# A change to a kernel

A Trainium2 kernel in Tile. Each change is traced through the code before it is run; then its result is given, and at the end why.

## The inputs

From the reference program:

~~~python
D_MODEL = 1024
BATCH = 1
SEQ = 256
DEPTH = 2
HEAD_DIM = 64
NSA_HEADS = 8
NSA_KV_GROUPS = 2
NSA_HPG = NSA_HEADS // NSA_KV_GROUPS
MOBA_HEADS = 8
CMP_STRIDE = 16
CMP_LEN = 2 * CMP_STRIDE
CMP_HIDDEN = 128
SEL_BLOCK = 64
SEL_TOPK = 16
WINDOW = 512
MOBA_BLOCK = 256
MOBA_TOPK = 3
Q_CHUNK = 128
ROPE_THETA = 10000.0
D_FF = -(-8 * D_MODEL // (3 * 256)) * 256
NEG = -1e30
FORCE_SCORE = 1e4
NSA_QW = NSA_HEADS * HEAD_DIM
NSA_KVW = NSA_KV_GROUPS * HEAD_DIM
NSA_GATEW = NSA_HEADS * 3
MOBA_W = MOBA_HEADS * HEAD_DIM
BRANCH_GATEW = 2 * D_MODEL
IN_SPLITS = (NSA_QW, NSA_KVW, NSA_KVW, NSA_KVW, NSA_KVW, NSA_KVW, NSA_KVW, NSA_GATEW, MOBA_W, MOBA_W, MOBA_W, BRANCH_GATEW)
IN_COLS = NSA_QW + 6 * NSA_KVW + NSA_GATEW + 3 * MOBA_W + BRANCH_GATEW
kernel_name = "nsa_moba_gated_hybrid_trunk"
_drawn_inputs = setup_inputs
def setup_inputs(seed: int = 0) -> dict:
    key = jax.random.key(seed)
    ks = jax.random.split(key, 24)
    def nrm(k, shape, s):
        return jax.random.normal(k, shape, jnp.float32) * s
    L, D, DH = DEPTH, D_MODEL, HEAD_DIM
    positions = (jnp.arange(SEQ, dtype=jnp.int32)[None, :] +
                 jax.random.randint(ks[2], (BATCH, 1), 0, 1024, dtype=jnp.int32)).astype(jnp.int32)
    return {
        "x": nrm(ks[0], (BATCH, SEQ, D), 1.0),
        "c": nrm(ks[1], (BATCH, D), 1.0),
        "positions": positions,
        "w_ada": nrm(ks[3], (L, D, 6 * D), 0.5 * D ** -0.5),
        "b_ada": nrm(ks[4], (L, 6 * D), 0.02),
        "norm_mix": 1.0 + nrm(ks[5], (L, D), 0.02),
        "norm_ffn": 1.0 + nrm(ks[6], (L, D), 0.02),
        "w_in": nrm(ks[7], (L, D, IN_COLS), D ** -0.5),
        "nsa_q_gain": 1.0 + nrm(ks[8], (L, DH), 0.02),
        "nsa_k_gain": 1.0 + nrm(ks[9], (L, DH), 0.02),
        "nsa_cmp_pe": nrm(ks[10], (L, CMP_LEN, DH), 0.1),
        "nsa_cmp_k_w1": nrm(ks[11], (L, CMP_LEN * DH, CMP_HIDDEN), (CMP_LEN * DH) ** -0.5),
        "nsa_cmp_k_w2": nrm(ks[12], (L, CMP_HIDDEN, DH), CMP_HIDDEN ** -0.5),
        "nsa_cmp_v_w1": nrm(ks[13], (L, CMP_LEN * DH, CMP_HIDDEN), (CMP_LEN * DH) ** -0.5),
        "nsa_cmp_v_w2": nrm(ks[14], (L, CMP_HIDDEN, DH), CMP_HIDDEN ** -0.5),
        "moba_q_gain": 1.0 + nrm(ks[15], (L, DH), 0.02),
        "moba_k_gain": 1.0 + nrm(ks[16], (L, DH), 0.02),
        "w_up_nsa": nrm(ks[17], (L, NSA_QW, D), NSA_QW ** -0.5),
        "w_up_moba": nrm(ks[18], (L, MOBA_W, D), MOBA_W ** -0.5),
        "w_out": nrm(ks[19], (L, D, D), D ** -0.5),
        "w_ffn_in": nrm(ks[20], (L, D, 2 * D_FF), D ** -0.5),
        "w_ffn_out": nrm(ks[21], (L, D_FF, D), D_FF ** -0.5),
    }
def setup_inputs(seed=0):
    import zlib
    import numpy as np
    out = dict(_drawn_inputs(seed))
    spreads = {}
    factors = {'norm_mix': 8.0,
     'norm_ffn': 6.443,
     'nsa_q_gain': 8.0,
     'nsa_k_gain': 8.0,
     'nsa_cmp_pe': 8.0,
     'moba_q_gain': 8.0,
     'moba_k_gain': 8.0}
    for name, (base, spread) in spreads.items():
        noise = np.random.default_rng([zlib.crc32(name.encode()), seed]).standard_normal(out[name].shape)
        drawn = base * np.exp(spread * noise) if base else spread * noise
        out[name] = __import__('jax').numpy.asarray(drawn.astype(out[name].dtype))
    for name, factor in factors.items():
        out[name] = (out[name] * factor).astype(out[name].dtype)
    return out
~~~

## The kernel

This version passes the check below. Parts that the changes do not touch are left out, as marked.

~~~python
import random
from collections import deque
import concourse.bass as bass
import concourse.tile as tile
from concourse import mybir
from concourse.masks import make_identity
F32 = mybir.dt.float32
F32R = mybir.dt.float32r
BF16 = mybir.dt.bfloat16
I32 = mybir.dt.int32
AF = mybir.ActivationFunctionType
ALU = mybir.AluOpType
AX = mybir.AxisListType
PSUM = bass.MemoryType.PSUM
P = 128
NEG = -1e30
EPS = 1e-6
# ... lines 18 to 43 left out
        self.kind, self.view, self.slot, self.name, self.dt = kind, view, kind.slots[0], name, dt
# ... lines 45 to 56 left out
        self.before, self.ops = {}, []
class Ref:
    def __init__(self, val, fn, part=None):
        self.val, self.fn, self.part = val, fn, part
# ... lines 61 to 67 left out
    def rearrange(self, *s, **k):
        return self._do(lambda a: a.rearrange(*s, **k))
    def bitcast(self, dt):
        return self._do(lambda a: a.bitcast(dt))
    def to_broadcast(self, s):
        return self._do(lambda a: a.to_broadcast(s))
    def of(self, part):
        return self if part is None else Ref(self.val, self.fn, (self.part or ()) + (part,))
def AP(x):
    return x.ap() if isinstance(x, Ref) else x
# ... lines 78 to 82 left out
class Op:
    def __init__(self, no, alts, key):
# ... lines 85 to 89 left out
        self.func, self.loads, self.forms, self.paced, self.then, self.loose = None, None, None, False, None, False
# ... lines 91 to 93 left out
OVER = {"PE": 0.0, "DVE": 0.08, "ACT": 0.1, "POOL": 0.0, "SP": 0.0, "Q": 0.0}
LAT = {"PE": 0.24, "DVE": 0.09, "ACT": 0.09, "POOL": 0.2, "SP": 0.0, "Q": 0.0}
TABLES = ((AF.Exp, AF.Tanh), (AF.Sin,), (AF.Silu, AF.Sin, AF.Tanh), (AF.Ln,))
SETS = {"exp_and_others": (AF.Exp, AF.Tanh), "silu_and_others": (AF.Silu, AF.Sin, AF.Tanh),
        "natural_log_exp_and_others": (AF.Ln, AF.Exp)}
SIZE = {F32: 4, F32R: 4, BF16: 2, I32: 4}
class Program:
# ... lines 101 to 106 left out
    FLAT, STICK = (P, P), 20.0
    filler, zeros = None, None
    BIAS = {"DVE": 0.8, "POOL": 0.5}
# ... lines 110 to 112 left out
    def slots(self, kind, aps, cells=None, psum=False):
        self.kinds[kind] = Kind([Slot(a, cells[i] if cells else [Cell()]) for i, a in enumerate(aps)], psum)
    def val(self, kind, view=lambda a: a, dt=None, spare=False):
        k = self.kinds[kind]
        v = Val(k, view, kind, dt)
        v.spare = spare
        k.queue.append(v)
        self.allvals.append(v)
        return Ref(v, lambda a: a)
# ... lines 122 to 207 left out
    def order(self):
# ... lines 209 to 216 left out
        for v in self.allvals:
            if v.ops:
                v.left, v.end, v.placed = v.ops, 0.0, False
                v.kind.queue.append(v)
# ... lines 221 to 226 left out
        dma = 0.0
        ready = [op for op in self.ops if not npred[op.no]]
        out = []
        eps = {"PE": 0.08, "DVE": 0.05, "ACT": 0.05, "POOL": 0.05, "SP": 0.0, "Q": 0.0}
# ... lines 231 to 234 left out
        def place(op):
            t = 0.0
            picks = []
            for v in op.acc:
                if not v.placed and v not in op.new:
                    parked.setdefault(id(v), []).append(op)
                    aside.add(op)
# ... lines 242 to 245 left out
            for v in op.new:
                k = v.kind
                i = taken.get(id(k), 0)
                taken[id(k)] = i + 1
                if k.queue[i] is not v:
                    if i == 0:
                        parked.setdefault(id(v), []).append(op)
                        aside.add(op)
# ... lines 254 to 273 left out
        while left:
# ... lines 275 to 280 left out
            for op in ready:
                if "SP" in op.alts and not op.loose and op.no != loads[0] and (
                        op.paced or self.ops[loads[0]].stage == "lead"):
# ... lines 284 to 328 left out
            for v, s in zip(op.new, picks):
                v.kind.queue.popleft()
                v.slot, v.placed = s, True
                ready += parked.pop(id(v), ())
                if v.kind.queue:
                    ready += parked.pop(id(v.kind.queue[0]), ())
# ... lines 335 to 351 left out
            if op.bytes:
                free[e] = t + c
                if e == "SP":
                    rate, rest = (412e3, 1.75) if op.stage == "lead" else (self.RATE, self.REST)
                    dma = max(dma, t + c + 0.1) + op.bytes / rate
                    end = dma + rest
# ... lines 358 to 370 left out
            if e == "SP":
                issued.add(op.no)
# ... lines 373 to 384 left out
    def fill(self, t0, t1):
# ... lines 386 to 388 left out
        t0 = max(t0, self.ended[z.first.no] + LAT["DVE"])
# ... lines 390 to 396 left out
        op = Op(-1, {"PE": (n * cost, [lambda: self.nc.tensor.matmul(
            bank.rearrange("p (a b) -> p a b", b=P), AP(zs), AP(zs)[:, None, :].to_broadcast([P, 4, P]),
# ... lines 399 to 417 left out
    def replay(self, steps, seed):
        rng = random.Random(seed)
        free = dict.fromkeys(LAT, 0.7)
        start, end, by = [], [], []
        dma, table, form, gaps = 0.0, (), self.FLAT, []
        for i, (e, op, c, deps) in enumerate(steps):
# ... lines 424 to 445 left out
            by.append(who)
            free[e] = t + c - OVER[e]
            if e == "SP":
# ... lines 449 to 453 left out
                dma = max(dma, t + c + 0.1) + op.bytes / 412e3 + pause
                end.append(dma + 1.9)
# ... lines 456 to 458 left out
        for gap, i in gaps:
            n = 0
            while i >= 0 and n < 14:
                no = steps[i][1].no
                to[no] = max(to.get(no, 0.0), min(gap, 3.0))
                j, n = by[i], n + 1
# ... lines 465 to 491 left out
class Engines:
# ... lines 493 to 495 left out
    def raw(self, eng, cost, fn, reads, writes):
        self.p.op({eng: (cost, [fn])}, reads, writes)
    @staticmethod
    def _psum(*rs):
        return any(isinstance(r, Ref) and r.val.kind.psum for r in rs)
    def _vec(self, engs, n, two, fn, reads, writes, psum=False, extra=0.0):
        alts = {}
        for e in engs:
            if e == "DVE":
                per = n if (two or psum) else n / 2
                alts[e] = (0.155 + per / 960 + extra, [lambda: fn(self.nc.vector)])
            else:
                alts[e] = (0.5 + n * (2.7e-3 if two else 2.0e-3) + extra, [lambda: fn(self.nc.gpsimd)])
        self.p.op(alts, reads, writes)
    def tt(self, out, a, b, op, engs=("DVE",), late=(), extra=0.0):
        self._vec(engs, cols(out), True, lambda v: v.tensor_tensor(AP(out), AP(a), AP(b), op=op),
                  [a, b, *late], [out], extra=extra)
    def stt(self, out, a, s, b, op0, op1, accum=None):
        kw = {} if accum is None else {"accum_out": accum}
        n = cols(out)
        self._vec(("DVE",), n, True,
                  lambda v: v.scalar_tensor_tensor(AP(out), AP(a), AP(s), AP(b), op0=op0, op1=op1,
                                                   **{k: AP(x) for k, x in kw.items()}),
                  [a, s, b], [out] + list(kw.values()))
    def ttr(self, out, a, b, op0, op1, init, accum, scale=1.0):
        self._vec(("DVE",), cols(out), True,
                  lambda v: v.tensor_tensor_reduce(AP(out), AP(a), AP(b), AP(scale), AP(init), op0, op1, AP(accum)),
                  [a, b, init, scale], [out, accum])
    def ts(self, out, a, s1, s2, op0, op1=None, engs=("DVE",)):
        kw = {} if op1 is None else {"op1": op1}
        self._vec(engs, cols(out), False,
                  lambda v: v.tensor_scalar(AP(out), AP(a), AP(s1), AP(s2), op0=op0, **kw),
                  [a, s1, s2], [out], psum=self._psum(a),
                  extra=0.12 if self._psum(a) and isinstance(s1, Ref) else 0.0)
    def copy(self, out, a, engs=("DVE",)):
        self._vec(engs, cols(out), False, lambda v: v.tensor_copy(AP(out), AP(a)), [a], [out], psum=self._psum(a))
    def reduce(self, out, a, op, negate=False):
        kw = {"negate": True} if negate else {}
        self._vec(("DVE",), cols(a), True, lambda v: v.tensor_reduce(AP(out), AP(a), op=op, axis=AX.X, **kw),
                  [a], [out])
    def recip(self, out, a):
        self._vec(("DVE",), cols(out), True, lambda v: v.reciprocal(AP(out), AP(a)), [a], [out])
    def act(self, out, a, func, scale=None, bias=None, accum=None, late=()):
        kw, reads = {}, [a]
        c = (0.17 if self._psum(a) else 0.215) + cols(out) / 1200
        if scale is not None:
            kw["scale"] = scale
            reads.append(scale)
            c += 0.08 if isinstance(scale, Ref) else 0.0
        if bias is not None:
            kw["bias"] = bias
            reads.append(bias)
            c += 0.08
        writes = [out]
        if accum is not None:
            kw["accum_out"] = accum
            writes.append(accum)
            c += 0.1
        op = self.p.op({"ACT": (c, [lambda: self.nc.scalar.activation(AP(out), AP(a), func,
                                                                      **{k: AP(x) for k, x in kw.items()})])},
                       reads + list(late), writes)
        if any(func in x for x in TABLES):
            op.func = func
            if self.table is not None and func in self.table.loads:
                op.preds[self.table.no] = self.table
            self.funcs.append(op)
# ... lines 562 to 568 left out
    def evac(self, out, a):
        n = cols(out)
        self.p.op({"ACT": (0.17 + n / 1200, [lambda: self.nc.scalar.activation(AP(out), AP(a), AF.Copy)]),
                   "DVE": (0.155 + n / 960, [lambda: self.nc.vector.tensor_copy(AP(out), AP(a))])}, [a], [out])
    def mm(self, out, lhsT, rhs, start, stop, cost=None):
        if cost is None:
            n = cols(rhs)
            full = str(AP(lhsT).dtype) == str(F32)
            cost = (4 * n / 2400 + 0.006) if full else n / 2400 + 0.0135
        op = self.p.op({"PE": (cost, [lambda: self.nc.tensor.matmul(AP(out), AP(lhsT), AP(rhs), start=start,
                                                                    stop=stop)])}, [lhsT, rhs], [out])
        self.formed(op, AP(lhsT).shape[0], AP(out).shape[0])
# ... lines 581 to 584 left out
    def term(self, out, lhsT, rhs, first):
# ... lines 586 to 590 left out
        def go():
            v.gone += 1
            self.nc.tensor.matmul(AP(out), AP(lhsT), AP(rhs), start=first, stop=v.gone == v.terms)
        n = cols(rhs)
        full = str(AP(lhsT).dtype) == str(F32)
        cost = (4 * n / 2400 + 0.006) if full else n / 2400 + 0.0135
        self.formed(self.p.op({"PE": (cost, [go])}, [lhsT, rhs], [out], term=s), P, P)
    def tr(self, out, a, ident):
        op = self.p.op({"PE": (0.109, [lambda: self.nc.tensor.transpose(AP(out), AP(a), AP(ident))])}, [a, ident], [out])
        self.formed(op, AP(a).shape[0], P)
    def dma(self, out, src, q="SP", least=60000):
        o = AP(out)
        n = SIZE[o.dtype]
        for d in o.shape:
            n *= d
        n = max(n, least)
        eng = {"SP": self.nc.sync, "ACT": self.nc.scalar}[q]
        return self.p.op({q: (0.43 if q == "SP" else 0.15, [lambda: eng.dma_start(AP(out), AP(src))])},
                         [src], [out], nbytes=n)
# ... lines 610 to 623 left out
def trunk_kernel(tc, pools, A):
    nc = tc.nc
    cp, ps, dr = pools
    L = A["w_in"].shape[0]
    D = A["x"].shape[-1]
    S = A["x"].shape[-2]
    DH = 64
    NT = S // P
    KD = D // P
    DFF = A["w_ffn_out"].shape[1]
    KF = DFF // P
    x_in = A["x"].rearrange("b s d -> (b s) d")
    out = A["out"].rearrange("b s d -> (b s) d")
    R = Program(nc)
    E_ = Engines(R)
    tt, stt, ttr, ts, act, evac, mm, tr, dma = (E_.tt, E_.stt, E_.ttr, E_.ts, E_.act, E_.evac, E_.mm, E_.tr, E_.dma)
    def tiles(kind, n, shape, dt=F32):
        R.slots(kind, [cp.tile(list(shape), dt, name=f"{kind}{i}", tag=f"{kind}{i}") for i in range(n)])
    def const(name, shape, dt=F32):
        tiles(name, 1, shape, dt)
        return R.val(name)
    banks = [ps.tile([P, 512], F32, name=f"bank{i}", tag=f"bank{i}") for i in range(8)]
    bc = [[Cell()] for _ in range(8)]
    R.filler = [(c[0], b) for c, b in zip(bc, banks)]
    for kind, ids in (("acc", (0, 1, 2)), ("s", (3, 4)), ("y", (5,)), ("t", (6, 7)), ("n", (0, 1, 2, 3, 4, 5))):
        R.slots(kind, [banks[i] for i in ids], [bc[i] for i in ids], psum=True)
# ... lines 650 to 652 left out
    def arena(kind, ids, spare=(), inturn=False):
        def fresh(i):
            return lambda dt: cp.tile([P, 2048], dt, name=f"{kind}{i}", tag=f"big{i}")
        R.kinds[kind] = Kind([Slot(first, [big[i]], fresh(i), i in spare) for i in ids], inturn=inturn)
    arena("raw", (0, 1, 2, 11), (11,))
    arena("lraw", (0, 1, 2, 17))
    arena("hi", (3, 4, 5, 15, 12), (15, 12))
    arena("lo", (6, 7, 8, 16, 13), (16, 13))
    arena("hp", (9, 10))
    arena("hd", (11,))
# ... lines 663 to 668 stand in the diff
    tiles("aw", 3, [P, 1024])
    tiles("gbc", 1, [P, 1024])
    tiles("grow", 1, [8, P])
    R.slots("gd", [dr.tile([8, P], F32, name="gd0", tag="gd0")])
    tiles("tmp", 6, [P, 512])
    tiles("at", 3, [P, 512])
# ... lines 675 to 677 left out
    tiles("w2", 2, [P, DH])
# ... lines 679 to 682 left out
        if tag not in R.kinds:
            tiles(tag, bufs, [P, n])
        return R.val(tag)
    def v3(t, b):
        return t.rearrange("p (a b) -> p a b", b=b)
    ident = const("ident", [P, P])
# ... lines 689 to 695 stand in the diff
    vecs = const("vecs", [P, NV + 35])
    rows = const("rows", [P, 256 * L])
    posi = vecs.of("pos")[:, NV:NV + 3].bitcast(I32)
    inv = vecs.of("inv")[:, NV + 3:NV + 35]
    gvec = [rows.of("g")[:, 256 * l:256 * (l + 1)] for l in range(L)]
    normT = vecs.of("norm")[:, :2 * L * KD].rearrange("p (a l k) -> p a l k", a=2, l=L)
    bT = vecs.of("b")[:, 2 * L * KD:8 * L * KD].rearrange("p (l s k) -> p l s k", l=L, s=6)
    peT = vecs.of("pe")[:, 8 * L * KD:NV].rearrange("p (l j) -> p l j", l=L)
    sincos = const("sincos", [P, 2, 3, 32])
    nsin = const("nsin", [P, 3, 2, 32])
    maskf = const("maskf", [P, 2 * P])
    zb = R.zeros = const("zb", [P, P], BF16)
    maskc = const("maskc", [P, NT, 256], BF16)
    rowv = const("rowv", [P, 1])
    hk = const("hk", [P, 64])
    hv = const("hv", [P, 128])
    kbd_tok = const("kbd_tok", [64, 128])
    vbd = [const(f"vbd{u}", [P, 128]) for u in range(2)]
    kbd = const("kbd", [P, 64])
    def pool_memset(v, val, eng="POOL"):
        e = {"POOL": nc.gpsimd, "DVE": nc.vector}[eng]
        E_.raw(eng, 0.2, lambda: e.memset(AP(v), val), [], [v])
    ada, mods = {}, {}
    def ada_tiles(l):
        if l not in ada:
            r, mod = {}, {}
            for nm, kind in (("m", 0), ("f", 3)):
                v = const(f"mod_{nm}{l}", [P, 2, KD])
                mod[kind] = v
                r["sh_" + nm] = v[:, 0]
# ... lines 726 to 734 stand in the diff
            b, nv = bT[:, :, kind], normT[:, a]
            stt(b, b, 1.0, nv, ALU.add, ALU.mult)
            ts(b, b, 2.0, None, ALU.mult)
# ... lines 738 to 744 stand in the diff
            if nm in ("m", "f"):
                kind = {"m": 0, "f": 3}[nm]
                for k in range(KD):
# ... lines 748 to 753 stand in the diff
            kind = {"g_m": 2, "g_f": 5}[nm]
            gcol = small(KD, "gcol", 2)
# ... lines 756 to 761 stand in the diff
    ada_due = [0.0]
    def modulation(l, nm):
        while nm + "_done" not in ada.get(l, {}):
            next(ada_it)
        return ada[l]["A_" + nm], ada[l]["sh_" + nm]
    def gate(l, nm):
        while nm + "_col" not in ada.get(l, {}):
            next(ada_it)
        gcol = ada[l][nm + "_col"]
        row, gd, bt = R.val("grow"), R.val("gd"), R.val("t")
        was, R.boost = R.boost, 300.0
        tr(bt[:KD, :P], gcol, ident)
        evac(row, bt[:KD, :P])
        dma(gd, row, least=0).loose = True
        g = ada[l][nm] = R.val("gbc")
        dma(g, gd.rearrange("k p -> (k p)")[None, :].to_broadcast([P, D]), least=0).loose = True
        R.boost = was
# ... lines 779 to 786 left out
    def split_unit(raw, kt, n, spare=False):
# ... lines 788 to 790 left out
        raw = raw[:, :w]
        with R.ahead():
            act(hi, raw, AF.Copy)
            tt(lo, raw, hi.bitcast(F32), ALU.subtract)
# ... lines 795 to 798 left out
    def load_unit(src, kt, n, whole=False, spare=False):
        raw = R.val("raw", spare=spare)
        if len(src.shape) == 3:
            for j in range(2):
                dma(raw.of(j)[:, :kt * n].rearrange("p (k j n) -> p k j n", k=kt, j=2)[:, :, j],
                    src[:, j].rearrange("(k p) n -> p k n", p=P))
        else:
            dma(raw[:, :kt * n].rearrange("p (k n) -> p k n", k=kt), src.rearrange("(k p) n -> p k n", p=P))
        ada_pace(PACE[0])
        if whole:
            u = Unit()
            u.whole, u.kt, u.n = raw[:, :kt * n].rearrange("p (k n) -> p k n", k=kt), kt, n
            return u
        return split_unit(raw, kt, n, spare)
    def mm3(o, xs, wh, wl, first):
        xh, xl = xs[:2]
        E_.term(o, xh, wh, first)
        E_.term(o, xh, wl, False)
        E_.term(o, xl, wh, False)
    def part(o, xs, u, k0, first):
        for k in range(u.kt):
            if u.whole is not None:
                E_.term(o[:, :u.n], xs[k0 + k][2], u.whole[:, k], first and k == 0)
                continue
            mm3(o[:, :u.n], xs[k0 + k], u.hi[:, k], u.lo[:, k], first and k == 0)
    def split_into(hi, lo, src, scale=None):
        if scale is None:
            act(hi, src, AF.Copy)
            tt(lo, src, hi.bitcast(F32), ALU.subtract)
        else:
            act(hi, src, AF.Copy, scale=scale)
            stt(lo, src, scale, hi.bitcast(F32), ALU.mult, ALU.subtract)
        return [(hi[:, j * P:(j + 1) * P], lo[:, j * P:(j + 1) * P]) for j in range(4)]
    def quarter(v, i, *path):
# ... lines 833 to 843 stand in the diff
        s2 = small(2, "ssx2")
        b, r = small(1, "ssx"), small(1, "rx")
        for i in range(2):
            xi, si, xo = x[t].of(i)[:, i * 512:(i + 1) * 512], s2.of(i)[:, i:i + 1], xr[i]
            R.op({"ACT": (0.84, [(lambda o, a, b: lambda: nc.scalar.activation(AP(o), AP(a), AF.Square, accum_out=AP(b)))
                                 (xo, xi, si)]),
                  "DVE": (0.77, [(lambda o, a, b: lambda: nc.vector.scalar_tensor_tensor(
                      AP(o), AP(a), 1.0, AP(a), op0=ALU.mult, op1=ALU.mult, accum_out=AP(b)))(xo, xi, si)])},
                 [xi], [xo, si])
            if i == 0:
                ts(b, si, 1.0 / D, EPS, ALU.mult, ALU.add)
        s1 = s2.of(1)[:, 1:2]
        if log:
            act(r, s1, AF.Ln, scale=1.0 / D, bias=b)
            act(r, r, AF.Exp, scale=-0.5)
        else:
            ts(r, s1, 1.0 / D, b, ALU.mult, ALU.add)
            E_.raw("POOL", 0.75, lambda: nc.gpsimd.tensor_tensor(AP(r), AP(r), AP(mhalf), op=ALU.pow), [r, mhalf], [r])
        return xr, r
    def table_soon(name):
        R.boost = 1000.0
        E_.preload(name)
        R.boost = 0.0
    def h_norm(t, log=True):
        xr, r = h_rstd(t, log)
        for i in range(2):
            xi, xo = x[t].of(i)[:, i * 512:(i + 1) * 512], xr[i]
            R.op({"ACT": (0.72, [(lambda o, a: lambda: nc.scalar.activation(AP(o), AP(a), AF.Copy, scale=AP(r)))(xo, xi)]),
                  "DVE": (0.45, [(lambda o, a: lambda: nc.vector.tensor_scalar(AP(o), AP(a), AP(r), None, op0=ALU.mult))
# ... lines 873 to 886 left out
    def h_chain_(t, Am, SHm):
        R.stage = R.stage[:1] + "h"
# ... lines 889 to 891 left out
        for half in range(2):
# ... lines 893 to 896 left out
            if half == 0 and t == 0:
                for k in range(4):
# ... lines 899 to 901 left out
                    act(u, i, AF.Identity, scale=Am[:, k:k + 1], bias=SHm[:, k:k + 1])
                    ts(d, i, Am[:, k:k + 1], SHm[:, k:k + 1], ALU.mult, ALU.add)
                    tt(v, d, u.bitcast(F32), ALU.subtract)
                    res.append((u, v))
                continue
            for k in range(4):
                kk = half * 4 + k
                o, i = h.of(k)[:, k * P:(k + 1) * P], b[:, k * P:(k + 1) * P]
                if half:
                    act(o, i, AF.Identity, scale=Am[:, kk:kk + 1], bias=SHm[:, kk:kk + 1])
                else:
                    ts(o, i, Am[:, kk:kk + 1], SHm[:, kk:kk + 1], ALU.mult, ALU.add)
# ... lines 914 to 916 left out
    for t in range(3):
        tiles(f"ct{t}", 1, [P, 4 if t < 2 else 1, DH])
        tiles(f"st{t}", 1, [P, 4 if t < 2 else 1, DH])
    def rope_tables(l, gt, late=()):
        G = gt.rearrange("p (a d) -> p a d", d=DH)
        for t in range(3):
# ... lines 923 to 928 left out
            tt(ct[:np_].rearrange("p a (h d) -> p (a h) d", h=2), g8,
               sincos[:np_, 0, t, None, :].to_broadcast([np_, 2 * na, 32]), ALU.mult, engs=("POOL",), late=late)
            tt(st[:np_].rearrange("p a (h d) -> p a h d", h=2), gs,
               nsin[:np_, t, None, :, :].to_broadcast([np_, na, 2, 32]), ALU.mult, engs=("POOL",), late=late)
            CT[t], ST[t] = ct, st
    def rope(src, nh, ci, t, rows=P):
        s3 = src.rearrange("p (h d) -> p h d", d=DH)
        s4 = src.rearrange("p (h two d) -> p h two d", two=2, d=32)
        n = nh * DH
        a, b = temp(n)[:rows], temp(n)[:rows]
        ctb = CT[t][:rows, ci, None, :].to_broadcast([rows, nh, DH])
        stb = ST[t][:rows, ci, None, :].rearrange("p o (two d) -> p o two d", two=2).to_broadcast([rows, nh, 2, 32])
        tt(a.rearrange("p (h d) -> p h d", d=DH), s3, ctb, ALU.mult)
        tt(b.rearrange("p (h two d) -> p h two d", two=2, d=32), s4[:, :, ::-1, :], stb, ALU.mult)
        return a, b
    def sumsq(srcs, n, tag):
# ... lines 945 to 947 left out
        for s, n_ in srcs:
            act(sq.of(o)[:, o:o + n_], s, AF.Square)
            o += n_
        ss = small(n, tag)
        E_.reduce(ss, v3(sq, DH), ALU.add)
        return ss
    def consts():
        pool_memset(zb, 0.0, "DVE")
        E_.raw("POOL", 0.8, lambda: make_identity(nc, AP(ident)), [], [ident])
# ... lines 957 to 963 stand in the diff
        pool_memset(maskf, 0.0)
        for z in (hk, hv, kbd_tok, *vbd):
            pool_memset(z, 0.0)
        E_.raw("POOL", 0.3, lambda: nc.gpsimd.iota(AP(ji), pattern=[[1, P]], base=0, channel_multiplier=-1), [], [ji])
        ts(maskf[:, P:], ji, 0.0, NEG, ALU.is_gt, ALU.mult)
        E_.raw("POOL", 0.6, lambda: nc.gpsimd.iota(AP(jc).rearrange("p (t h n) -> p t h n", t=NT, h=8),
                                                   pattern=[[-P, NT], [0, 8], [16, 32]], base=31,
                                                   channel_multiplier=-1), [], [jc])
        ts(maskc.rearrange("p t n -> p (t n)"), jc, 0.0, NEG, ALU.is_gt, ALU.mult)
        ts(rowv, ji[:, 0:1], -31.0, None, ALU.is_le)
    def angles():
        tiles("posf", 1, [P, 3])
        posf = R.val("posf")
        E_.copy(posf, posi, engs=("POOL",))
        ang, kk, kt = (temp(96) for _ in range(3))
        a3 = ang.rearrange("p (a b) -> p a b", b=32)
        po = ("POOL",)
        tt(a3, posf[:, :, None].to_broadcast([P, 3, 32]), inv[:, None, :].to_broadcast([P, 3, 32]), ALU.mult, engs=po)
        MAGIC = 12582912.0
        ts(kk, ang, 1.0 / TWO_PI, 0.0, ALU.mult, ALU.add, engs=po)
        ts(kk, kk, MAGIC, 0.0, ALU.add, ALU.add, engs=po)
        ts(kk, kk, -MAGIC, 0.0, ALU.add, ALU.add, engs=po)
        for c in (C1, C2, C3, C4):
            ts(kt, kk, -c, 0.0, ALU.mult, ALU.add, engs=po)
            tt(ang, ang, kt, ALU.add, engs=po)
        PIF = 3.1415925
        ts(ang, ang, PIF, -PIF, ALU.min, ALU.max, engs=po)
        act(sincos[:, 1].rearrange("p a b -> p (a b)"), ang, AF.Sin)
        act(ang, ang, AF.Abs)
        ts(ang, ang, -1.0, TWO_PI / 4, ALU.mult, ALU.add, engs=po)
        act(sincos[:, 0].rearrange("p a b -> p (a b)"), ang, AF.Sin)
        ts(nsin[:, :, 0, :], sincos[:, 1], -1.0, 0.0, ALU.mult, ALU.add, engs=po)
        E_.copy(nsin[:, :, 1, :], sincos[:, 1], engs=po)
    COLS = [(512, 512), (1024, 280), (0, 512), (1304, 512)]
    NC0 = 1816
    def lead_in(bs, h, W):
        R.stage = "lead"
        cc = R.val("ccol")
        dma(cc, A["c"])
        for t in range(NT):
            dma(x[t], x_in[t * P:(t + 1) * P])
        adas, raws = {}, {}
        def load(k):
            adas[k] = R.val("sa")
            src = A["w_ada"][0, :2 * D].rearrange("(j k p) c -> p j k c", j=2, p=P)[:, :, k]
            dst = adas[k].rearrange("p (j c) -> p j c", j=2)
            for js in ((slice(0, 1), slice(1, 2)) if k < HALVED else (slice(0, 2),)):
                dma(dst.of(js.start)[:, js] if k < HALVED else dst, src[:, js])
            raws[k] = R.val("lraw", lambda a: a[:, :NC0])
            dma(raws[k], W[k * P:(k + 1) * P, :NC0])
        dma(vecs, A["vecs"], q="ACT")
        table_soon("silu_and_others")
        load(0)
        load(1)
        dma(rows, A["rows"], least=400000)
# ... lines 1019 to 1022 left out
        R.first = True
        cg = R.val("ccol")
        act(cg, cc, AF.Tanh, scale=0.5)
        stt(cg, cg, 1.0, cc, ALU.add, ALU.mult)
        for i in range(2):
            b = R.val("acc")
            with R.burst():
                for k in range(4):
                    tr(b[:, k * P:(k + 1) * P], cg[:, 4 * i + k:4 * i + k + 1].to_broadcast([P, P]), ident)
            act(crow.of(i)[:, i * 512:(i + 1) * 512], b, AF.Copy)
# ... lines 1033 to 1037 left out
                for k in range(2):
                    for t in range(NT):
                        c0 = (q % 2) * 256 + k * P
                        tr(b[:, (k * NT + t) * P:(k * NT + t + 1) * P], xr[t][q // 2][:, c0:c0 + P], ident)
            xT[q] = R.val("pt" if q < 3 else "tmp")
            act(xT[q], b, AF.Copy)
        ada_ready()
# ... lines 1045 to 1050 stand in the diff
        jt = [(3, 0), (3, 1), (0, 0), (1, 0), (0, 1), (1, 1), (2, 0), (2, 1)]
        for j, t in jt:
            bs[(j, t)] = R.val({0: "acc", 1: "acc" if t == 0 else "y", 2: "s", 3: "t"}[j])
        ds, hiv, lov = R.val("hd"), R.val("hp", dt=F32R), R.val("hp", dt=F32R)
        for k in range(KD):
            if k == 2:
                masks()
            R.key = LEAD_KEY * (KD - k)
            for j in range(2):
                ada_dot((adas[k].of(j) if k < HALVED else adas[k])[:, j * D:(j + 1) * D], 0, j, k, mod.of(k)[:, j, k:k + 1])
            with R.ahead():
                d, hi, lo = (a.of(k)[:, k * 256:(k + 1) * 256] for a in (ds, hiv, lov))
                act(d, xT[k // 2][:, (k % 2) * 256:(k % 2 + 1) * 256], AF.Identity,
                    scale=mod.of(k)[:, 1, k:k + 1], bias=mod.of(k)[:, 0, k:k + 1])
                act(hi, d, AF.Copy)
                tt(lo, d, hi.bitcast(F32), ALU.subtract)
# ... lines 1067 to 1070 left out
            if k in WHOLE:
                for j, t in jt:
                    c0, n = COLS[j]
                    E_.term(bs[(j, t)][:, :n], d[:, t * P:(t + 1) * P], raws[k][:, c0:c0 + n], k == 0)
# ... lines 1075 to 1079 left out
    def sublayer_mix(l, h):
        W = A["w_in"][l]
# ... lines 1082 to 1101 left out
        def post_grpA(t, b1, b2):
            R.stage = f"{l}postA"
            kvd = temp()
            act(kvd.rearrange("p (c u d) -> p c u d", u=2, d=DH),
                v3(b1[:, :256], DH)[:, :, None, :].to_broadcast([P, 4, 2, DH]), AF.Copy)
            ss = sumsq([(b1[:, 256:384], 128), (b2[:, 0:128], 128)], 4, "ss4")
            r = rstd_of(ss, 4, 1.0 / DH, EPS, "r4")
            kk = temp(256)
            for br, src in ((0, b1[:, 256:384]), (1, b2[:, 0:128])):
                a, c = rope(src, 2, 1, t)
                tt(kk.of(br)[:, br * 128:(br + 1) * 128], a, c, ALU.add)
            v = R.val("vsw").rearrange("p (b c) -> p b c", b=2)
            act(v.of(0)[:, 0], b1[:, 384:512], AF.Copy)
# ... lines 1115 to 1122 stand in the diff
            gates[t] = g
            bt = trans4(kvd)
            for i in range(2):
                for par in range(2):
                    pr = slice(par * 64, par * 64 + 64)
                    src = bt[pr].rearrange("p (c i j r) -> p c i j r", c=4, i=8, r=2)[:, :, :, :, par]
                    dst = E[i].of((t, par))[pr].rearrange("p (c u) -> p c u", c=4)[:, :, t * 64:(t + 1) * 64] \
                        .rearrange("p c (i j) -> p c i j", j=8)
                    pe = peT[pr, l, None, None, i * 8:(i + 1) * 8].to_broadcast([64, 4, 8, 8])
                    tt(dst, src, pe, ALU.add, extra=0.08)
            tt(v3(kk, DH), v3(kk, DH), r[:, :, None].to_broadcast([P, 4, DH]), ALU.mult)
# ... lines 1134 to 1138 left out
        def post_qa(t, b):
            R.stage = f"{l}post"
            ss = sumsq([(b, 512)], 8, "ss8")
            a, c = rope(b, 8, 0, t)
            rqa[t] = rstd_of(ss, 8, 1.0, DH * EPS, "rqa")
            q = temp()
            tt(q.rearrange("p (c g d) -> p g c d", c=4, g=2), a.rearrange("p (g c d) -> p g c d", g=2, c=4),
               c.rearrange("p (g c d) -> p g c d", g=2, c=4), ALU.add)
            qaT[t] = heads_T(quarter(qv, t, t), q)
        def post_qb(t, b):
            R.stage = f"{l}post"
            ss = sumsq([(b, 512)], 8, "ss8")
            a, c = rope(b, 8, 2, t)
            rqb[t] = rstd_of(ss, 8, 1.0, DH * EPS, "rqb")
            tt(a, a, c, ALU.add)
            qbT[t] = heads_T(quarter(qv, 2 + t, 2 + t), a)
        def post_kb(t, b):
            R.stage = f"{l}post"
            ss = sumsq([(b, 512)], 8, "ss8")
            a, c = rope(b, 8, 3, t)
            r = rstd_of(ss, 8, 1.0 / DH, EPS, "rkb")
            tt(a, a, c, ALU.add)
            tt(v3(a, DH), v3(a, DH), r[:, :, None].to_broadcast([P, 8, DH]), ALU.mult)
# ... lines 1162 to 1171 left out
        def mk_gbr(c):
            if c < 2:
                tgv[c] = R.val("tg")
            def post(t, b):
                g = quarter(tgv[c % 2], c // 2 * 2 + t, c // 2, t)
                with R.ahead():
                    act(g, b, AF.Tanh, scale=0.5)
# ... lines 1179 to 1195 left out
                    if kh == 0:
                        bs[t] = R.val("acc")
                    part(bs[t], h[t], u, 4 * kh, kh == 0)
            for t in range(NT):
                post(t, bs[t])
        def mlp():
# ... lines 1202 to 1209 stand in the diff
                w2.append(w)
            b = R.val("y")
            with R.burst():
                mm(b[:, :P], identb, zb, True, False)
                for i in range(8):
                    for kv in range(2):
# ... lines 1216 to 1218 left out
                            m0 = 32 * kv + jh
                            mm(b[r0:r0 + 31, :P], Ej[:, m0:m0 + 31, i], w1[kv][:, jh * 8 + i], False, i == 7,
                               cost=0.07)
            s = R.val("at")[:, :P]
            act(s, b[:, :P], AF.Copy)
            o = b[:, P:P + 60]
# ... lines 1225 to 1248 stand in the diff
                tt(a[pr], a[pr], c[pr], ALU.add)
                ts(kbd_tok[pr, g * 64:(g + 1) * 64], a[pr], r[pr], None, ALU.mult)
            for u in range(2):
                for g in range(2):
                    pr = slice(u * 64 + g * 32, u * 64 + g * 32 + 32)
                    act(vbd[u][pr, g * 64:(g + 1) * 64], b2[pr, 64:], AF.Copy)
# ... lines 1255 to 1258 left out
        def softmax_T(s, t, nh, rq_small, cols_, gate):
# ... lines 1260 to 1265 left out
            for i in range(nh):
                ttr(p3.of(i)[:, i], S3[:, i], m, ALU.add, ALU.max, -3.0e38, mx.of(i)[:, i:i + 1])
# ... lines 1268 to 1270 left out
            for i in range(nh):
                act(p3.of(i)[:, i], p3.of(i)[:, i], AF.Exp, bias=nb[:, i:i + 1], scale=cols_[i],
                    accum=rs.of(i)[:, i:i + 1])
            ri = small(4, "ri", 6)[:, :nh]
            E_.recip(ri, rs[:, :nh])
            if gate is not None:
                gate(ri)
            rib = ri[:, :, None].to_broadcast([P, nh, nk])
            alts = {"DVE": (0.69, [lambda: nc.vector.tensor_tensor(AP(p3), AP(p3), AP(rib), op=ALU.mult)])}
            alts["ACT"] = (nh * (0.19 + nk / 1200) + 0.1,
                           [(lambda i: lambda: nc.scalar.activation(AP(p3)[:, i], AP(p3)[:, i], AF.Copy,
                                                                    scale=AP(ri)[:, i:i + 1]))(i) for i in range(nh)])
            alts["POOL"] = (nh * (0.46 + nk * 1.0e-3),
                            [(lambda i: lambda: nc.gpsimd.tensor_scalar(AP(p3)[:, i], AP(p3)[:, i], AP(ri)[:, i:i + 1], 0.0,
                                                                        op0=ALU.mult, op1=ALU.add))(i) for i in range(nh)])
# ... lines 1286 to 1292 left out
        def nsa_cmp(t):
# ... lines 1294 to 1303 left out
            tt(sc4, s[:, :256].rearrange("p (c g n) -> p c g n", g=2, n=32),
               rq_pg[:, :, :, None].to_broadcast([P, 4, 2, 32]), ALU.mult)
            nm = small(8, "nmc", 2)
            sc3 = v3(sc, 32)
            E_.reduce(nm, sc3, ALU.max, negate=True)
            tt(sc3, sc3, nm[:, :, None].to_broadcast([P, 8, 32]), ALU.add)
            act(sc, sc, AF.Exp)
            rs = small(8, "rsc", 2)
            E_.reduce(rs, sc3, ALU.add)
            E_.recip(rs, rs)
            gt = gates[t].rearrange("p (g c b) -> p c g b", g=2, b=3)
            rs2 = rs.rearrange("p (c g) -> p c g", g=2)
            tt(rs2, rs2, gt[:, :, :, 0], ALU.mult)
            tt(sc3, sc3, rs[:, :, None].to_broadcast([P, 8, 32]), ALU.mult)
# ... lines 1318 to 1324 left out
        def nsa(t):
# ... lines 1326 to 1335 left out
            for p0 in range(0, 4, npair):
# ... lines 1337 to 1343 left out
                for g in range(2):
                    def rbc(nb, mx):
                        stt(pb(nb), pb(mx), -1.0, rqv[:, g, p0:p0 + npair, None].to_broadcast([P, npair, 2]),
                            ALU.mult, ALU.mult)
                    def gate(ri):
                        tt(pb(ri), pb(ri), gv[:, g, p0:p0 + npair, 1:3], ALU.mult)
                    cols_ = [rq[:, g * 4 + p0 + i // 2:g * 4 + p0 + i // 2 + 1] for i in range(nh)]
                    pts[g] = softmax_T(s[g], t, nh, rbc, cols_, gate)
                if y is None:
                    y = R.val("y")
                    mm(v3(y, P), identb, zb[:, None, :].to_broadcast([P, 4, P]), True, False)
# ... lines 1355 to 1368 left out
        def moba(t):
# ... lines 1370 to 1376 left out
            for p0 in range(0, 4, npair):
# ... lines 1378 to 1384 left out
                for g in range(2):
                    def rbc(nb, mx):
                        stt(nb, mx, -1.0, rqv[:, g, p0:p0 + npair], ALU.mult, ALU.mult)
# ... lines 1388 to 1402 left out
        SP = {"qa": [(kv_, 3), (ev, 2)], "qb": [(ev, 2), (ev, 3)], "kb": [(vv, 2), (vv, 3)]}
# ... lines 1404 to 1416 left out
        else:
            rope_tables(l, gvec[l], [ada[l - 1]["g_f"]])
            R.stage = f"{l}grpA"
            b1, b2 = {}, {}
            us = [(c0, n, bb, kh, win(c0, n, kh, True)) for c0, n, bb in ((512, 512, b1), (1024, 280, b2))
# ... lines 1422 to 1427 left out
            for t in range(NT):
                post_grpA(t, b1[t], b2[t])
            dense(0, 512, spilled(post_qa, SP["qa"]) if "qa" in SPILL[l] else post_qa)
        PACE[0] = ADA_PACE[l][0]
        mlp()
        if l:
            dense(1304, 512, spilled(post_qb, SP["qb"]) if "qb" in SPILL[l] else post_qb)
        dense(1816, 512, spilled(post_kb, SP["kb"]) if "kb" in SPILL[l] else post_kb)
        dense(2328, 512, post_vb)
        for t in range(NT):
# ... lines 1438 to 1443 stand in the diff
            dense(2840 + c * 512, 512, mk_gbr(c))
        mT = [[], []]
        mv = [R.val("mT", dt=F32R) for _ in range(NT)]
        R.stage = f"{l}ups"
        gate(l, "g_m")
        for c in range(2):
            cs_ = slice(c * 512, (c + 1) * 512)
            bs = {}
            for w, ys in (("w_up_nsa", yaT), ("w_up_moba", ybT)):
                u = load_unit(A[w][l][:, cs_], 4, 512, UPS_WHOLE[l])
# ... lines 1454 to 1456 left out
            for t in range(NT):
                m1, m2 = temp(), temp()
                stt(m1, tg[(c, t)], 1.0, bs[("w_up_nsa", t)], ALU.add, ALU.mult)
                stt(m2, tg[(2 + c, t)], 1.0, bs[("w_up_moba", t)], ALU.add, ALU.mult)
                tt(m1, m1, m2, ALU.add)
                mT[t] += split_into(quarter(mv[t], 2 * c, c, 0), quarter(mv[t], 2 * c + 1, c, 1), trans4(m1), 0.5)
        WO = A["w_out"][l]
        R.stage = f"{l}wout"
# ... lines 1465 to 1470 left out
        table_soon("natural_log_exp_and_others")
# ... lines 1472 to 1478 left out
    def resid(l, t, c, b, g, e0=0, e1=512):
        cs_ = slice(c * 512 + e0, c * 512 + e1)
        r = temp(e1 - e0)
        R.boost = HBOOST[t] if l < L - 1 or g is ada[l]["g_m"] else 0.0
        with R.ahead():
            tt(r, b[:, e0:e1], g[:, cs_], ALU.mult)
            xx = x[t].of(c)
            xx = (xx.of(e0) if e1 - e0 < 512 else xx)[:, cs_]
            tt(xx, xx, r, ALU.add)
        R.boost = 0.0
        return xx
    def sublayer_ffn(l, h):
        W = A["w_ffn_in"][l]
        R.stage = f"{l}ffn"
        aT = {t: [] for t in range(NT)}
        av = []
        def post(t, n, bg, bu):
# ... lines 1496 to 1498 left out
            with R.ahead(AHEAD[1]):
                tt(th, th, bu[:, :n], ALU.mult)
# ... lines 1501 to 1507 left out
            with R.ahead(AHEAD[2]):
                act(hi, bt[:, :n], AF.Copy)
                tt(lo, bt[:, :n], hi.bitcast(F32), ALU.subtract)
# ... lines 1511 to 1542 left out
        WO = A["w_ffn_out"][l]
        R.stage = f"{l}fout"
# ... lines 1545 to 1547 left out
        for i in range(nu):
            ada_pace(PACE[0])
            raw = R.val("raw")
            dma(raw.rearrange("p (k n) -> p k n", k=2), WO[i * 256:(i + 1) * 256].rearrange("(k p) n -> p k n", p=P))
            us.append(split_unit(raw, 2, D, l < L - 1 and i >= nu - 4))
# ... lines 1553 to 1565 left out
        R.boost = 0.0
        hn = []
        if l < L - 1:
            table_soon("natural_log_exp_and_others")
        for t in range(NT):
            for c in range(2):
# ... lines 1572 to 1574 left out
                for e0, e1 in parts[(t, c)]:
                    xx = resid(l, t, c, bs[(t, c)], ada[l]["g_f"], e0, e1)
                    dma(out[t * P:(t + 1) * P, c * 512 + e0:c * 512 + e1], xx)
# ... lines 1578 to 1590 left out
def kernel(**inputs):
# ... lines 1592 to 1596 left out
    L, D = inputs["norm_mix"].shape
# ... lines 1598 to 1600 left out
    for nm in "kv":
        w = host[f"nsa_cmp_{nm}_w1"]
        host[f"nsa_cmp_{nm}_w1"] = w.reshape(L, -1, P, w.shape[-1]).transpose(0, 2, 1, 3).reshape(L, P, -1)
# ... lines 1604 to 1616 left out
    host["rows"] = np.repeat(gains.reshape(1, -1), P, axis=0)
    arrays, aps = {}, {}
    for name, a in host.items():
        a = np.ascontiguousarray(a)
        arrays["in_" + name] = a
        aps[name] = nc.dram_tensor("in_" + name, a.shape, mybir.dt.from_np(a.dtype), kind="ExternalInput").ap()
    shape = tuple(inputs["x"].shape)
    aps["out"] = nc.dram_tensor("out_0", shape, F32, kind="ExternalOutput").ap()
# ... lines 1625 to 1630 left out
~~~

## The check

Each version is built for the chip and then run in the instruction-level simulator with its race detector on. The run must end, and the outputs must be finite and agree with the reference within bounds. A version can fail by a data race, a semaphore race, a deadlock, NaN or inf, wrong values, a read of memory that it has not written, or a refusal by the build. The simulator fills memory that was never written with NaN and refuses most reads of bytes that still belong to an earlier tile. Tile gives a tile its slot at its first write; tiles of one tag take their slots in the order in which the code first writes them, while other ready work may be reordered; a deadlock over slots is found when the kernel is built.

## Change 1, to the kernel above

~~~diff
--- before.py
+++ after.py
@@ -663,6 +663,7 @@
     arena("sa", (12, 13, 14, 15, 16))
     for kind in ("e", "kk", "qq", "ve", "tg"):
         arena(kind, (12, 13, 14, 15, 16), inturn=True)
+    arena("mw", (11, 17))
     arena("yy", (17, 11, 12, 13, 14), inturn=True)
     arena("mT", (9, 10))
     arena("aT", (15, 16, 12, 13, 14, 11), inturn=True)
@@ -689,7 +690,7 @@
     identb = const("identb", [P, P], BF16)
     sel = const("sel", [P, 60])
     tiles("ccol", 2, [P, KD])
-    mhalf = const("mhalf", [P, 1])
+    mhalf, eps1, eps64 = (const(n, [P, 1]) for n in ("mhalf", "eps1", "eps64"))
     crow = const("crow", [P, D])
     x = [const(f"x{t}", [P, D]) for t in range(NT)]
     NV = 2 * L * KD + L * 6 * KD + L * 16
@@ -726,9 +727,17 @@
                 r["A_" + nm] = v[:, 1]
             ada[l], mods[l] = r, mod
         return mods[l], ada[l]
+    def ada_sum(w, col):
+        stt(w, w, 0.5, crow, ALU.mult, ALU.mult, accum=col)
+    def ada_mod(l, k0):
+        v = mods[l][k0]
+        stt(v[:, 1], v[:, 1], 2.0, normT[:, k0 // 3, l], ALU.mult, ALU.mult)
+        tt(v, v, bT[:, l, k0:k0 + 2], ALU.add)
     def ada_dot(w, l, kind, k, col):
         by = normT[:, kind // 3, l, k:k + 1] if kind in (1, 4) else 0.5
-        ttr(w, w, crow, ALU.mult, ALU.add, bT[:, l, kind, k:k + 1], col, by)
+        E_._vec(("DVE",), 1024, True, lambda v: v.tensor_tensor_reduce(
+            AP(w), AP(w), AP(crow), AP(by), AP(bT)[:, l, kind, k:k + 1], ALU.mult, ALU.add, AP(col)),
+                [w, crow, by, bT], [w, col], extra=0.06 if kind in (1, 4) else 0.0)
     def ada_ready():
         ts(normT, normT, 0.5, None, ALU.mult)
         for a, kind in enumerate((1, 4)):
@@ -738,7 +747,7 @@
     def ada_rows(l, kind, k, col):
         aw = R.val("aw")
         dma(aw, A["w_ada"][l, kind * D + k * P:kind * D + (k + 1) * P]).paced = True
-        ada_dot(aw, l, kind, k, col)
+        ada_sum(aw, col)
     def ada_all():
         for l, nm in ((0, "g_m"), (0, "f"), (0, "g_f"), (1, "m"), (1, "g_m"), (1, "f"), (1, "g_f")):
             mod, _ = ada_tiles(l)
@@ -748,6 +757,7 @@
                     for j in range(2):
                         ada_rows(l, kind + j, k, mod[kind].of((j, k))[:, j, k:k + 1])
                         if (k, j) == (KD - 1, 1):
+                            ada_mod(l, kind)
                             ada[l][nm + "_done"] = True
                         yield
                 continue
@@ -756,6 +766,7 @@
             for k in range(KD):
                 ada_rows(l, kind, k, gcol.of(k)[:, k:k + 1])
                 if k == KD - 1:
+                    tt(gcol, gcol, bT[:, l, kind], ALU.add)
                     ada[l][nm + "_col"] = gcol
                 yield
     ada_it = ada_all()
@@ -833,11 +844,12 @@
         for p_ in path:
             v = v.of(p_)
         return v[:, i * 512:(i + 1) * 512]
+    def rsqrt(r, ss, mul, add, rows=P):
+        act(r[:rows], ss[:rows], AF.Ln, scale=mul, bias={EPS: eps1, DH * EPS: eps64}[add][:rows])
+        act(r[:rows], r[:rows], AF.Exp, scale=-0.5)
     def rstd_of(ss, n, mul, add, tag):
         r = small(n, tag)
-        ts(r, ss, mul, add, ALU.mult, ALU.add)
-        mh = mhalf.to_broadcast([P, n])
-        E_.raw("POOL", 0.5 + 0.22 * n, lambda: nc.gpsimd.tensor_tensor(AP(r), AP(r), AP(mh), op=ALU.pow), [r, mhalf], [r])
+        rsqrt(r, ss, mul, add)
         return r
     def h_rstd(t, log):
         xr = [temp(), temp()]
@@ -957,7 +969,8 @@
         E_.copy(identb, ident)
         idv = ident.rearrange("p (v j c i) -> p v j c i", v=2, j=2, c=2)[:, :, :, :, :15]
         tt(sel.rearrange("p (v c i) -> p v c i", v=2, c=2), idv[:, :, 0], idv[:, :, 1], ALU.add)
-        pool_memset(mhalf, -0.5, "DVE")
+        for v, c in ((mhalf, -0.5), (eps1, EPS), (eps64, DH * EPS)):
+            pool_memset(v, c, "DVE")
     def masks():
         ji = R.val("at", lambda a: a[:, :P].bitcast(I32))
         jc = R.val("at", lambda a: a.bitcast(I32))
@@ -1045,6 +1058,7 @@
         R.first = False
         R.key = 4.0
         angles()
+        table_soon("natural_log_exp_and_others")
         rope_tables(0, gvec[0])
         R.key = 0.0
         mod = ada_tiles(0)[0][0]
@@ -1115,8 +1129,10 @@
             act(v.of(1)[:, 1], b2[:, 128:256], AF.Copy)
             vsw[t] = v
             g = R.val("gates")
-            act(g, b2[:, 256:280], AF.Tanh, scale=0.5)
-            ts(g, g, 0.5, 0.5, ALU.mult, ALU.add)
+            ts(g, b2[:, 256:280], -80.0, None, ALU.max)
+            act(g, g, AF.Exp, scale=-1.0)
+            ts(g, g, 1.0, None, ALU.add)
+            E_.recip(g, g)
             if t == 0:
                 g0 = g.rearrange("p (h c) -> p h c", c=3)[:, :, 0]
                 ts(g0, g0, rowv, None, ALU.mult)
@@ -1202,8 +1218,8 @@
             R.stage = f"{l}mlp"
             w1, w2 = [], []
             for nm in "kv":
-                raw = R.val("raw")
-                dma(raw, A[f"nsa_cmp_{nm}_w1"][l])
+                raw = R.val("mw")
+                dma(raw, A[f"nsa_cmp_{nm}_w1"][l]).paced = True
                 w1.append(raw.rearrange("p (j h) -> p j h", h=128))
                 w = R.val("w2")
                 dma(w, A[f"nsa_cmp_{nm}_w2"][l])
@@ -1225,24 +1241,24 @@
             mm(o, s, sel, True, True)
             hx, h2 = small(60, "hx", 1), small(60, "h2", 1)
             act(hx, o, AF.Copy)
-            act(h2, o, AF.Square)
-            ts(h2, h2, 0.044715, 1.0, ALU.mult, ALU.add)
-            tt(h2, h2, hx, ALU.mult)
-            act(h2, h2, AF.Tanh, scale=0.7978845608028654)
-            stt(h2, h2, 1.0, hx, ALU.add, ALU.mult)
+            act(h2, o, AF.Square, scale=0.044715 ** 0.5)
+            ts(h2, h2, 4.4715, 1.0, ALU.min, ALU.add)
+            stt(h2, hx, 10.0, h2, ALU.min, ALU.mult)
+            act(h2, h2, AF.Exp, scale=2 * 0.7978845608028654)
+            ts(h2, h2, 1.0, None, ALU.add)
+            E_.recip(h2, h2)
+            stt(h2, h2, 1.0, hx, ALU.subtract, ALU.mult)
             h4 = h2.rearrange("p (a g i) -> p a g i", a=2, g=2)
-            ts(hk.rearrange("p (g i) -> p g i", g=2)[:, :, :15], h4[:, 0], 0.5, None, ALU.mult)
+            ts(hk.rearrange("p (g i) -> p g i", g=2)[:, :, :15], h4[:, 0], -1.0, None, ALU.mult)
             for u in range(2):
-                ts(hv.rearrange("p (u g i) -> p u g i", u=2, g=2)[:, u, :, :15], h4[:, 1], 0.5, None, ALU.mult)
+                ts(hv.rearrange("p (u g i) -> p u g i", u=2, g=2)[:, u, :, :15], h4[:, 1], -1.0, None, ALU.mult)
             b2 = b[:, 192:320]
             with R.burst():
                 mm(b2[:64, :64], hk, w2[0], True, True)
                 mm(b2[:, 64:], hv, w2[1], True, True)
             sq, ss, r = small(64, "sqc", 1), small(1, "ssc", 1), small(1, "rc", 1)
             act(sq[:64], b2[:64, :64], AF.Square, accum=ss[:64])
-            ts(r[:64], ss[:64], 1.0 / DH, EPS, ALU.mult, ALU.add)
-            E_.raw("POOL", 1.5, lambda: nc.gpsimd.tensor_tensor(AP(r)[:64], AP(r)[:64], AP(mhalf)[:64], op=ALU.pow),
-                   [r, mhalf], [r])
+            rsqrt(r, ss, 1.0 / DH, EPS, 64)
             a, c = rope(b2[:64, :64], 1, 0, 2, rows=64)
             for g in range(2):
                 pr = slice(g * 32, g * 32 + 32)
@@ -1438,6 +1454,7 @@
             nsa(t)
         for t in range(NT):
             moba(t)
+        table_soon("exp_and_others")
         for c in range(4):
             if c == 2:
                 PACE[0] = ADA_PACE[l][1]
~~~

### Trace

1. The hunks in order, without judgement.
 - `arena("mw", (11, 17))`: a new kind over big slots 11 and 17.
 - `eps1`, `eps64`: two new [P,1] constants beside `mhalf`.
 - `ada_sum`, `ada_mod`; `ada_dot` rewritten around `tensor_tensor_reduce`.
 - `ada_rows` calls `ada_sum`; `ada_all` adds `ada_mod` and a `tt` on `gcol`.
 - `rsqrt` by Ln and Exp on ACT replaces Pool pow in `rstd_of`.
 - `consts` memsets the two constants.
 - A table preload after `angles()` and another after `moba`.
 - Gates by Exp and reciprocal.
 - The `w1` loads use `mw`, paced.
 - GELU by Exp; its rstd by `rsqrt`.

2. Does `ada_sum` plus `ada_mod` equal the old dot? `ada_ready` halves `normT` to n/2 and makes the scale bias (b+1)·(n/2)·2 = (b+1)n. The old value for kinds 1 and 4 was (n/2)·Σw·crow + (b+1)n. Now col = 0.5·Σ, then `stt(v[:, 1], v[:, 1], 2.0, normT[:, k0 // 3, l], ...)` gives 0.5Σ·2·(n/2) = (n/2)Σ, and the `tt` adds the bias. For shift kinds 0 and 3 it is 0.5Σ + b, as before.
 Shapes: `bT` is [P, l, 6, KD], so `bT[:, l, k0:k0+2]` is [P,2,8], the shape of `v`. `normT[:, k0 // 3, l]` is [P,8], with index 0 for k0=0 and 1 for k0=3. The algebra agrees.

3. Is `ada_mod` run once per modulation, after all the columns? The loop runs k=0..7 and j=0..1; at (7,1) all 16 columns have been recorded, then `ada_mod`, then `_done`. `modulation` drains the generator until `_done`, so readers are recorded afterwards. The layer 0 "m" pair is absent from the `ada_all` list; it comes from `ada_dot` in `lead_in`, which still adds bias and norm itself, so nothing is added twice. `ada_mod` reads `mods[l]`, set by `ada_tiles(l)` at the top of each trip. It names `v` without a part, while the column writes carry part (j,k); the overlap code is left out, but `Am`/`SHm` already read the whole value after writes to parts in this way.

4. Does `accum_out` of `scalar_tensor_tensor` sum? `h_rstd` uses that instruction, with mult and mult, to get a sum of squares interchangeable with ACT's accumulator, so it sums over the free axis. Both inputs are full-partition SBUF operands starting in one quadrant.

5. The `gcol` path: the old value was 0.5Σ + bT. The new `tt(gcol, gcol, bT[:, l, kind], ALU.add)` at k=7 adds [P,8] to [P,8] before `_col` is published. `gate` transposes it only after that. Equal.

6. `ada_dot`: the positional arguments are out, a, b, scale, init, op0, op1, accum, as in `ttr`. The `by` float among the reads also occurred in `ttr`. The lambda captures the arguments of its own call. Reads of whole `bT` (part "b") still follow the writes by `ada_ready`.

7. `rsqrt`: who writes `eps1` and `eps64`? The loop in `consts` does, through the tracked `pool_memset`, on DVE; `act` appends `bias` to its reads, so the dependency is recorded. The dictionary keys are `EPS` and `DH * EPS`, and the printed callers pass exactly those two expressions. Ln(mul·ss + add) then Exp(−0.5·) is (mul·ss + add)^−0.5. Zero rows in the compressed keys (columns 15..31 of each half of `hk`) give ss = 0 and Ln(1e-6), which is finite. With rows=64, `ss[:64]` and `eps1[:64]` are both written. ACT accepts a [P,1] bias. As for accuracy, the Trainium skill measures Exp off by at most 165 ULP, about 2e-5 relative; with gains of 8 the scores reach a few hundred, so the exponent moves by about 0.01 at most. That is small.

8. Could a wrong activation table be active? The skill on ScalarE says a missing function yields a wrong result silently, but that the back end puts a load before every activation that needs one, and that `natural_log_exp_and_others` holds both ln and exp. The preloads are placed after Sin (angles) and after the attention Exps, before `mk_gbr`'s Tanh. `SETS` has both names. The body of `preload` is left out; an Exp that moves across the second preload is in either set.

9. Gates: max(x,−80), then exp(−x) ≤ e^80 = 5.5e34, plus 1, reciprocal: sigmoid(x), equal to 0.5·tanh(x/2)+0.5. For large x, exp goes to 0 and the result is 1. DVE reads PSUM as its one tensor input. The row-zero masking follows as before.

10. GELU: the Square gives 0.044715x²; min 4.4715, plus 1; times min(x,10). The largest product is 10·5.4715 = 54.7; times 1.5958 it is 87.3, below the fp32 overflow point of 88.7. For x below −10 the argument is at most about −87 and exp goes towards 0. Then r = 1/(1+e), and (r−1)·x = −x·sigmoid(2u); the factor −1.0 into `hk` and `hv` restores the sign, and 0.5x(1+tanh u) = x·sigmoid(2u). The saturated branch differs negligibly, since sigmoid is already 1 there. Equal and finite.

11. `mw`: does the shape fit? `w1` is 2048×128 rearranged to [P, 16·128] = [P,2048], exactly one big tile. Two values per layer fit two slots.

12. Can `mw` deadlock over slots? Slot 11 also serves `hd`, spare `raw`, `yy` and `aT`; slot 17 serves `lraw` and `yy`. In layer 0, `ds` (11) and `lraw` (17) are read by the lead matmuls, which need nothing from `mlp`, so both free. Spare `raw` values are freed by their splits or matmuls. `yy` starts with 17, 11: could it take both before `mw`? `order` hands out `yy` by queue; the printed calls put `nsa` before `moba`, and an nsa output built on the compressed branch follows `mlp`. The exact `yy` lines are left out. In layer 1, `aT` (11) frees at the end of layer 0's fout, before the dense work. `.paced` only defers a load until it is first in the list of unissued loads; earlier loads do not need `mlp`. No cycle is visible.

13. The `raw` ring loses two occupants and Pool loses its pow work; both only relax pressure. The new constants are a few bytes per partition.

14. Weighing: the algebra, shapes, first writes and overflow limits all close. The riskiest new access is the `mw` write into slots 11 and 17, closed as far as printed by the `yy` queue following `mlp`; second is the table state, closed by automatic loads. The forecast is a pass, with residual risk of a slot deadlock in the lines left out.

Verdict before the run: it passes the check (chance of passing: 79 in 100).

### Result

The version passed the check. It also gave the right result on a Trainium2 chip.

## Why change 1 passed

A near version produced NaN or inf:

~~~text
NonfiniteError: dt.float32@h20_165_set:[[60, 128], [1, 60]]_acted has 931 nonfinite elements, 12.122395833333334%
~~~

From that version to this one:

~~~diff
--- before.py
+++ after.py
@@ -1130,6 +1130,7 @@
             vsw[t] = v
             g = R.val("gates")
-            act(g, b2[:, 256:280], AF.Exp, scale=-1.0)
-            ts(g, g, 1e30, 1.0, ALU.min, ALU.add)
+            ts(g, b2[:, 256:280], -80.0, None, ALU.max)
+            act(g, g, AF.Exp, scale=-1.0)
+            ts(g, g, 1.0, None, ALU.add)
             E_.recip(g, g)
             if t == 0:
@@ -1241,9 +1242,9 @@
             hx, h2 = small(60, "hx", 1), small(60, "h2", 1)
             act(hx, o, AF.Copy)
-            act(h2, o, AF.Square)
-            ts(h2, h2, 0.044715, 1.0, ALU.mult, ALU.add)
-            tt(h2, h2, hx, ALU.mult)
+            act(h2, o, AF.Square, scale=0.044715 ** 0.5)
+            ts(h2, h2, 4.4715, 1.0, ALU.min, ALU.add)
+            stt(h2, hx, 10.0, h2, ALU.min, ALU.mult)
             act(h2, h2, AF.Exp, scale=2 * 0.7978845608028654)
-            ts(h2, h2, 1e30, 1.0, ALU.min, ALU.add)
+            ts(h2, h2, 1.0, None, ALU.add)
             E_.recip(h2, h2)
             stt(h2, h2, 1.0, hx, ALU.subtract, ALU.mult)
~~~

The place most likely to break was the compressed-token GELU, where tanh became `act(h2, h2, AF.Exp, scale=2 * 0.7978845608028654)`. Exp has no ceiling, and `hx` is unbounded in the code.

The clamps now stand before it: `ts(h2, h2, 4.4715, 1.0, ALU.min, ALU.add)` and `stt(h2, hx, 10.0, h2, ALU.min, ALU.mult)`. The largest positive product is 10 · 5.4715 = 54.715, and times 1.59577 it is 87.3, under the fp32 limit of about 88.72. A very negative `hx` only sends Exp to 0. Where a clamp bites, the sigmoid, formed here from the reciprocal and 1, already rounds to 0 or 1 in fp32, so the value is kept.

The near version clamped after: `ts(h2, h2, 1e30, 1.0, ALU.min, ALU.add)` followed the Exp. The message names an activation's `[60, 128]` result with 931 nonfinite elements; 128 · 60 = 7680 and 931/7680 is 12.12%. Its `h20` is slot 0 of `h2`, since `tiles` names a tile `f"{kind}{i}"`; `hx`, also activated and 60 wide, would be `hx0`. The later `min` would have made inf finite, but the checker rejects the activation's output itself. The deciding rule comes from the message: a nonfinite activation result fails, even on the way. The near version on the chip: not run.

The trace in hindsight. Step 10 decided it: it bounds the Exp argument at 87.3, and the recount gives the same.

Step 13 is false in "Pool loses its pow work": the `else` branch of `h_rstd` still records `nc.gpsimd.tensor_tensor(AP(r), AP(r), AP(mhalf), op=ALU.pow)`; two of the three printed sites go.

Step 7's "at most 165 ULP" holds as measured on [1,2); the skill page also computes 187 over [-10,10]. Its score size and 0.01 are guesses, and it gives no Ln error; the pass settles that accuracy for these inputs.

Step 12 rested on left-out `yy` lines; the finished build settles its deadlock doubt. Step 8 rested on the left-out `preload`; the chip's right result settles the table doubt for this build.

To carry over. When a tanh or sigmoid is rewritten with Exp and a reciprocal, bound the largest Exp argument in numbers and check that the clamp stands before the Exp, since a `min` after it comes too late for a checker that inspects each activation's output.
